# A change to a kernel

A Trainium2 kernel in raw Bass. Each change is traced through the code before it is run; then its result is given, and at the end why.

## The inputs

From the reference program:

~~~python
D_MODEL = 1024
BATCH = 1
SEQ = 512
DEPTH = 1
CHUNK = 64
Q_BLOCK = 128
NORM_EPS = 1e-5
POOL_WIDTH = D_MODEL // 2
POOL_WINDOWS = (2, 4, 8, 16)
POOL_GROUPS = len(POOL_WINDOWS)
POOL_GROUP_DIM = POOL_WIDTH // POOL_GROUPS
DIFF_HEADS = 4
DIFF_HEAD_DIM = 64
DIFF_V_DIM = 2 * DIFF_HEAD_DIM
DIFF_WIDTH = DIFF_HEADS * DIFF_V_DIM
QK_WIDTH = DIFF_HEADS * 2 * DIFF_HEAD_DIM
MIX_WIDTH = POOL_WIDTH + DIFF_WIDTH
IN_WIDTH = POOL_WIDTH + 2 * QK_WIDTH + DIFF_WIDTH
ROT_DIM = DIFF_HEAD_DIM // 4
ROPE_THETA = 500000.0
MEM_LEN = 256
X_HEADS = 4
X_HEAD_DIM = D_MODEL // X_HEADS
N_EXPERTS = 32
TOP_K = 4
D_EXPERT = D_MODEL
SWIGLU_ALPHA = 1.702
SWIGLU_LIMIT = 7.0
EXPERT_BLOCK = 128
HEAD_DIM = 64
RWKV_HEADS = 12
RWKV_WIDTH = RWKV_HEADS * HEAD_DIM
DECAY_LORA = 64
ICLR_LORA = 64
GATE_LORA = 128
ATTN_GROUPS = ((128, 1), (512, 4), (2048, 16))
HEADS_PER_GROUP = 4
ATTN_HEADS = HEADS_PER_GROUP * len(ATTN_GROUPS)
ATTN_WIDTH = ATTN_HEADS * HEAD_DIM
ATTN_BLOCK = 128
def setup_inputs(seed=0):
    out = dict(first_inputs(seed))
    for name, value in second_inputs(seed + 1).items():
        if name != "x":
            out[name + "_2"] = value
    return out
def setup_inputs(seed=0):
    import zlib
    import numpy as np
    out = dict(_drawn_inputs(seed))
    spreads = {}
    factors = {'lambda_k2': 5.774,
     'xattn_norm_g': 8.0,
     'mem_norm_g': 6.171,
     'b_gu': 32.221,
     'b_down': 35.615,
     'g_post_mix_2': 3.784,
     'w2_2': 8.0,
     'lnx_w_2': 4.282,
     'lnx_b_2': 8.0,
     'g_pre_ffn_2': 2.891,
     'g_post_ffn_2': 3.934,
     'ffn_norm_g': 4.378,
     'b_router': 6.622}
    for name, (base, spread) in spreads.items():
        noise = np.random.default_rng([zlib.crc32(name.encode()), seed]).standard_normal(out[name].shape)
        drawn = base * np.exp(spread * noise) if base else spread * noise
        out[name] = __import__('jax').numpy.asarray(drawn.astype(out[name].dtype))
    for name, factor in factors.items():
        out[name] = (out[name] * factor).astype(out[name].dtype)
    return out
~~~

## The kernel

This version passes the check below. Parts that the changes do not touch are left out, as marked.

~~~python
import math
from contextlib import ExitStack, nullcontext
import concourse.bass as bass
from concourse import mybir
from concourse.alu_op_type import AluOpType as ALU
F32 = mybir.dt.float32
F32R = mybir.dt.float32r
BF16 = mybir.dt.bfloat16
I32 = mybir.dt.int32
U32 = mybir.dt.uint32
ACT = mybir.ActivationFunctionType
AX = mybir.AxisListType
P = 128
D = 1024
KD = D // P
S = 512
NT = S // P
MEM = 256
MT = MEM // P
EPS1 = 1e-5
# ... lines 21 to 23 left out
HD = 64
LAM_INIT = 0.2
XH = 4
XD = D // XH
# ... lines 28 to 31 left out
RT = RW // P
# ... lines 33 to 36 left out
SLOT = 2048
NSLOT = 6
UC = 256
# ... lines 40 to 47 left out
NCOLS = sum(n for _, n in COLS.values())
# ... lines 49 to 70 left out
        cols = src.shape[-1] * (src.shape[1] if len(src.shape) == 3 else 1)
        dst = self.buf[:, u % NSLOT, 0:cols]
        return dst.rearrange("p (q n) -> p q n", q=src.shape[1]) if len(src.shape) == 3 else dst
    def load(self, eng, n):
        upto = min(self.next_use + n + NSLOT - 1, self.hold)
        while self.next_load < upto:
            u = self.next_load
            if u >= NSLOT:
                eng.wait_ge(self.used, u - NSLOT + 1)
            eng.dma_start(self.slot(u, self.units[u]), self.units[u]).then_inc(self.landed[u % NSLOT], 16)
            self.next_load += 1
    def take(self, eng, k, cols=UC):
# ... lines 83 to 89 left out
class Machine:
    def __init__(self, nc, ctx, dram, units):
        self.nc, self.dram, self.ctx = nc, dram, ctx
        self.ring = Ring(nc, ctx, units)
        self.psum = ctx.enter_context(nc.psum_tensor("psum", [P, 8, 512], F32))
        self.ps = [self.psum[:, i, :] for i in range(8)]
        self.X = ctx.enter_context(nc.sbuf_tensor("X", [P, NT, D], F32))
        self.cols = ctx.enter_context(nc.sbuf_tensor("cols", [P, NCOLS], F32))
        self.ident = ctx.enter_context(nc.sbuf_tensor("ident", [P, P], F32))
        self.subln = ctx.enter_context(nc.sbuf_tensor("subln_scaled", [P, 1], F32))[:, :]
        self.waited = self.sem("pool_waited")
# ... lines 101 to 106 left out
    def sem(self, name):
        return self.ctx.enter_context(self.nc.semaphore(name))
# ... lines 109 to 113 left out
    def col(self, name, i=0, n=1):
        o, _ = COLS[name]
        return self.cols[:, o + i:o + i + n]
    def const(self, name, more=0):
        o, n = CONST[name]
        return self.dram["consts"][:, o:o + n + more]
    def row(self, name, part=P):
        o, n = ROWS[name]
        return self.dram["rows"][0:1, o:o + n].to_broadcast([part, n])
class Signal:
    def __init__(self, m, name):
        self.sem, self.base = m.named(name)
        self.m, self.name = m, name
    def at(self, n):
        return self.base + n
    def end(self, n):
# ... lines 130 to 147 stand in the diff
    tmp = st.enter_context(nc.sbuf_tensor(m.name("norm_stats"), [P, 4, nt], F32))
    squares, mean, root, scaled, turned, loaded, rowed, stored, whole, rounded = stage_signals(
        m, "norm_squares", "norm_mean", "norm_root", "norm_scaled", "norm_turned", "row_loaded",
# ... lines 151 to 156 left out
    with nc.Block() as block:
        @block.sync
        def _(sp):
            m.ring.load(sp, 0)
        @block.scalar
        def _(act):
            if row is not None:
                act.dma_start(rowb[:, :], row).then_inc(loaded.sem, 16)
            for t in range(nt):
                sink = xn if xn is not src else m.psum[:, 2 * t:2 * t + 2, :].rearrange("p a b -> p (a b)")
                sink = sink[:, t, :] if xn is not src else sink
                nc.scalar.activation(sink, src[:, t, :], ACT.Square,
                                     accum_out=tmp[:, 0, t:t + 1]).then_inc(squares.sem, 1)
# ... lines 170 to 241 left out
            def _(pe):
                for t in range(nt):
                    pe.wait_ge(final.sem, final.at(t + 1))
                    for k in range(KD):
                        last = nc.tensor.transpose(ps[k][:, t * P:(t + 1) * P], xn[:, t, k * P:(k + 1) * P], m.ident[:, :])
                        if t == nt - 1:
                            last.then_inc(turned.sem, 1)
# ... lines 249 to 257 left out
    def __init__(self, m, buffers, ahead=0, widths=None, places=None):
# ... lines 259 to 261 left out
        self.high, self.low = buffers
        self.rounded, self.ready = stage_signals(m, "weights_rounded", "weights_split")
    def parts_of(self, i):
        u, n = self.first + i, SLOT if self.widths is None else self.widths[i]
        high, low = self.places[i][0] if i in self.places else (self.high[:, i % 2, :], self.low[:, i % 2, :])
        return u, self.m.ring.buf[:, u % NSLOT, 0:n], high[:, 0:n], low[:, 0:n]
    def round(self, act, i):
        ring, (u, w, high, low) = self.m.ring, self.parts_of(i)
        act.wait_ge(ring.landed[u % NSLOT], 16 * (u // NSLOT + 1))
        before = self.places[i][1] if i in self.places else i - 2
        if before is not None and before >= 0:
            act.wait_ge(ring.used, self.first + before + 1)
        self.m.nc.scalar.copy(high, w).then_inc(self.rounded.sem, 1)
    def rest(self, dve, i):
        u, w, high, low = self.parts_of(i)
        dve.wait_ge(self.rounded.sem, self.rounded.at(i + 1))
        self.m.nc.vector.tensor_tensor(low, w, high.bitcast(F32), ALU.subtract).then_inc(self.ready.sem, 1)
    def head(self, dve):
        u, w, high, low = self.parts_of(0)
# ... lines 281 to 283 left out
    def take(self, pe, k, cols=UC):
        ring = self.m.ring
# ... lines 286 to 289 left out
        shape = lambda z: z[:, 0:k * cols].rearrange("p (k n) -> p k n", k=k)
        return tuple(shape(z) for z in self.parts_of(i)[2:4])
    def end(self, n):
        self.rounded.end(n), self.ready.end(n)
# ... lines 294 to 302 left out
def split_tiles(m, pe, w, x, ktiles, tiles, i, done, n=S, banks=8):
    for j in range(tiles):
        split_tile(m, w, x, ktiles, j, (i + j) % banks, n).then_inc(done.sem, 1)
def project_first(m, x, split, up, qk, v, y, tabs):
    nc, ps = m.nc, m.ps
    done, freed, loaded, angle, sines, roped, pooled, partner, pool_out, y_rounded = stage_signals(
        m, "tile_done", "tile_freed", "tables_loaded", "angle_step", "sines", "rot_done", "pooled", "partner_used", "pool_done",
        "y_rounded")
# ... lines 311 to 315 left out
    with nc.Block() as block:
        @block.sync
        def _(sp):
            m.ring.load(sp, 8)
# ... lines 320 to 377 left out
        def _(dve):
# ... lines 379 to 429 left out
            for g in range(4):
                V.scalar_tensor_tensor(y_low[:, g, :], ps[4 + g][:, :], m.col("pool_scale", g), y_high[:, g, :].bitcast(F32),
                                       ALU.mult, ALU.subtract)
# ... lines 433 to 460 stand in the diff
    sb = lambda name, shape: st.enter_context(nc.sbuf_tensor(name, shape, F32))
    mask, sc, a, aT = sb("mask_diff", [P, S]), sb("scores", [P, 2, 2, S]), sb("weights", [P, 2, S]), sb("weights_T", [P, 2, S])
    o, sq, stat, small = sb("o", [P, N, P]), sb("o_squares", [P, N, P]), sb("stats", [P, N, 2, 4]), sb("o_stats", [P, 4, N])
    y_high, y_low = y
    loaded, scored, maxed, expd, combined, turned, turned_out, made, out_copied, vs, os_, oturn, y_rounded, squared = stage_signals(
# ... lines 466 to 469 left out
        def _(sp):
            m.ring.load(sp, mod.UNITS)
# ... lines 472 to 594 left out
def add_projection(m, x, split, fetch=None):
    nc, ps = m.nc, m.ps
    done, freed, fetched = stage_signals(m, "tile_done", "tile_freed", "tokens_loaded")
    with nc.Block() as block:
        @block.sync
        def _(sp):
            m.ring.load(sp, 4)
            if fetch is not None:
                sp.dma_start(fetch[0][:, :, :], fetch[1].rearrange("(t p) d -> p t d", p=P)).then_inc(fetched.sem, 16)
                sp.wait_ge(fetched.sem, fetched.at(16))
        @block.tensor
        def _(pe):
            for u in range(4):
                w = split.take(pe, KD)
                for t in range(NT):
                    i = 4 * u + t
                    if i >= 8:
                        pe.wait_ge(freed.sem, freed.at(i - 7))
                    split_token_tile(m, w, x, KD, t, i % 8, t == 0).then_inc(done.sem, 1)
        @block.scalar
        def _(act):
            for u in range(1, 4):
                split.round(act, u)
        @block.vector
        def _(dve):
            for i in range(16):
                if i % 4 == 0 and i < 12:
                    split.rest(dve, i // 4 + 1)
                dve.wait_ge(done.sem, done.at(i + 1))
                z = m.X[:, i % 4, i // 4 * UC:(i // 4 + 1) * UC]
                nc.vector.tensor_tensor(z, ps[i % 8][:, 0:UC], z, ALU.add).then_inc(freed.sem, 1)
    split.end(4), done.end(16), freed.end(16), fetched.end(16 if fetch is not None else 0)
def memory_kv(m, x, split, kT, vm, biases):
    nc, ps = m.nc, m.ps
    done, freed = stage_signals(m, "tile_done", "tile_freed")
    with nc.Block() as block:
        @block.sync
        def _(sp):
            m.ring.load(sp, 8)
        @block.tensor
        def _(pe):
            for u in range(8):
                w = split.take(pe, KD)
                if u >= 4:
                    pe.wait_ge(freed.sem, freed.at(2 * u - 6))
                if u < 4:
                    split_tiles(m, pe, w, x, KD, 2, 2 * u, done, n=MEM)
                    continue
                for t in range(MT):
                    split_token_tile(m, w, x, KD, t, (2 * u + t) % 8, t == 0).then_inc(done.sem, 1)
        @block.gpsimd
        def _(pool):
            biases.split(pool)
        @block.scalar
        def _(act):
            biases.load(act)
            for i in range(16):
                if i % 2 == 0 and i < 14:
                    split.round(act, i // 2 + 1)
                act.wait_ge(done.sem, done.at(i + 1))
                dst = kT[:, i, :] if i < 8 else vm[:, i % 2, (i - 8) // 2 * UC:((i - 8) // 2 + 1) * UC]
                nc.scalar.copy(dst, ps[i % 8][:, 0:UC]).then_inc(freed.sem, 1)
        @block.vector
        def _(dve):
            for u in range(1, 8):
                split.rest(dve, u)
    split.end(8), done.end(16), freed.end(16)
def project_to(m, x, split, dst, tiles):
    nc, ps = m.nc, m.ps
    done, freed = stage_signals(m, "tile_done", "tile_freed")
    with nc.Block() as block:
        @block.sync
        def _(sp):
            m.ring.load(sp, tiles // 2)
        @block.tensor
        def _(pe):
            for u in range(tiles // 2):
                w = split.take(pe, KD)
                if u >= 4:
                    pe.wait_ge(freed.sem, freed.at(2 * u - 6))
                split_tiles(m, pe, w, x, KD, 2, 2 * u, done)
        @block.scalar
        def _(act):
            for i in range(tiles):
                if i % 2 == 0 and i < tiles - 2:
                    split.round(act, i // 2 + 1)
                act.wait_ge(done.sem, done.at(i + 1))
                nc.scalar.copy(dst[:, i, :], ps[i % 8][:, :]).then_inc(freed.sem, 1)
        @block.vector
        def _(dve):
            for u in range(1, tiles // 2):
                split.rest(dve, u)
    split.end(tiles // 2), done.end(tiles), freed.end(tiles)
def cross_attention(m, st, q, kT, vm, o, split):
    nc, ps = m.nc, m.ps
    N = XH * NT
    scale = XD ** -0.5
    sb = lambda name, shape: st.enter_context(nc.sbuf_tensor(name, shape, F32))
    p, pT, stat = sb("x_probs", [P, 4, MEM]), sb("x_probs_T", [P, 2, MT, S]), sb("x_stats", [P, N, 4])
    o_high, o_low = o
    scored, maxed, expd, combined, turned, turned_out, made, out_copied, vs, biased, o_rounded = stage_signals(
        m, "scored", "maxed", "exponentials", "combined", "turned", "turned_copied", "av_done", "av_copied", "soft_step",
        "exp_bias", "y_rounded")
    with nc.Block() as block:
        @block.sync
        def _(sp):
            m.ring.load(sp, 0)
# ... lines 702 to 759 left out
        def _(dve):
            V = nc.vector
            for i in range(N + 5):
# ... lines 763 to 775 left out
                if i >= NT + 4 and (i - 4) % NT == 0:
                    h = (i - 4) // NT - 1
                    for c in range(2):
                        dve.wait_ge(o_rounded.sem, o_rounded.at(2 * h + c + 1))
                        V.tensor_tensor(o_low[:, 2 * h + c, :], ps[6 + c][:, :], o_high[:, 2 * h + c, :].bitcast(F32),
                                        ALU.subtract).then_inc(out_copied.sem, 1)
    scored.end(N), maxed.end(N), expd.end(N), combined.end(N), turned.end(N), turned_out.end(2 * XH)
    made.end(2 * XH), out_copied.end(2 * XH), vs.end(N), biased.end(N), o_rounded.end(2 * XH)
class SplitBiases:
# ... lines 785 to 791 stand in the diff
            act.dma_start(full[E * i:E * i + E, :], m.dram["b_gu"]).then_inc(loaded.sem, 16)
    def split(self, pool):
        Q, full, bias, loaded, step = self.m.nc.gpsimd, self.full, self.bias, self.loaded, self.step
# ... lines 795 to 808 left out
def experts(m, st, lists, members, late, bias, eye, table, hidden):
    nc, ps, ring = m.nc, m.ps, m.ring
    sb = lambda name, shape, dt=F32: st.enter_context(nc.sbuf_tensor(name, shape, dt))
    x = sb("expert_x", [P, D])
    x_high, x_low, h_high, h_low = (sb(n, [P, KD, P], F32R) for n in ("expert_x_high", "expert_x_low", "expert_h_high", "expert_h_low"))
    high, low = sb("weights_high", [P, 4, SLOT], F32R), sb("weights_low", [P, 4, SLOT], F32R)
# ... lines 815 to 820 left out
        h_rounded, h_split, down_done, y_copied, y_stored, sel_g_ready, rounded, ready, onehot, listed = stage_signals(
            m, "index_ready", "x_gathered", "x_turned", "x_rounded", "x_ready", "gu_done", "gate_ready", "gu_freed", "sigmoid_done",
            "h_step", "h_ready", "h_turned", "h_rounded", "h_split", "down_done", "y_copied", "y_stored", "sel_gu_ready",
            "weights_rounded", "weights_split", "rank_onehot", "listed")
# ... lines 825 to 830 left out
    N = UE + DNN - U0
# ... lines 832 to 1073 left out
    nc, ps = m.nc, m.ps
    R0, R1 = CAP // P, S // P
    N = NT * TOPK
    at = lambda kb, name, shape, dt=F32: place.at(kb, f"exit_{name}", shape, dt)
    fetched = [at(32 + 4 * i if i < 15 else 128 + 4 * (i - 15), "fetched", [D]) for i in range(17)]
    xn = [fetched[4 * t if t else 16] for t in range(NT)]
# ... lines 1080 to 1082 left out
    rowb, stat = at(124, "norm_row", [D]), at(140, "norm_stats", [NT, 6])
# ... lines 1084 to 1098 left out
    added, weighed, squares, mean, root, scaled, turned, whole_made, rounded, over_added, diagonal, summed, cleared, dense_turned, dense_copied, shifted, over_tables = stage_signals(
        m, "experts_added", "row_weighed", "norm_squares", "norm_mean", "norm_root", "norm_scaled", "norm_turned",
        "norm_whole", "norm_rounded", "over_added", "gate_diagonal", "rows_summed", "over_cleared", "turned",
        "turned_copied", "shifted", "over_tables")
    landed = [Signal(m, f"fetched{i}") for i in range(N)]
    over_landed = [Signal(m, f"fetched_over{i}") for i in range(4)]
    rows, rows_over = (z.rearrange("e s d -> (e s) d") for z in (table, table_over))
# ... lines 1106 to 1367 left out
        sb = lambda name, shape: st.enter_context(m.nc.sbuf_tensor(m.name(name), shape, F32))
        self.silu_c, self.row, self.ones = sb("silu_c", [P, KD, 32]), sb("mod_row", [P, 2, UC]), sb("mod_ones", [P, 1])
        self.silu, self.made, self.copied, self.turned, self.step, self.cleared = stage_signals(
            m, "silu_done", "mod_made", "mod_copied", "mod_turned", "mod_step", "mod_cleared")
    UNITS = 3 * D // UC
# ... lines 1373 to 1375 left out
    def start(self, act):
        act.wait_ge(self.cleared.sem, self.cleared.at(1))
        self.m.nc.scalar.activation(self.silu_c[:, :, 0], self.m.col("c", 0, KD), ACT.Silu).then_inc(self.silu.sem, 1)
# ... lines 1379 to 1403 left out
        m, V, h = self.m, self.m.nc.vector, self.half
# ... lines 1405 to 1413 left out
def gate_row(m, columns, row):
    nc, ps = m.nc, m.ps
    done, = stage_signals(m, "tile_done")
    with nc.Block() as block:
        @block.sync
        def _(sp):
            m.ring.load(sp, 0)
        @block.tensor
        def _(pe):
            for k in range(KD):
                ins = nc.tensor.matmul(ps[k // 4][:, k % 4 * P:(k % 4 + 1) * P], columns[:, k:k + 1].to_broadcast([P, P]),
                                       m.ident[:, :], start=True, stop=True)
            ins.then_inc(done.sem, 1)
        @block.vector
        def _(dve):
# ... lines 1429 to 1445 stand in the diff
                if j == 0:
                    pe.wait_ge(loaded.sem, loaded.at(48))
                pe.wait_ge(freed.sem, freed.at(j + 1))
                if j >= 4:
                    pe.wait_ge(partner.sem, partner.at(j - 3))
# ... lines 1451 to 1469 left out
        def _(act):
            act.dma_start(rot[:, :], m.const("rot2")).then_inc(loaded.sem, 16)
            act.dma_start(cs[:, :], m.const("cos2")).then_inc(loaded.sem, 16)
            act.dma_start(sn[:, :], m.const("sin2")).then_inc(loaded.sem, 16)
            for i in range(n_qk + n_v):
                if i < n_qk and i % 2 == 0:
# ... lines 1476 to 1481 stand in the diff
                else:
                    u, t = (i - n_qk) // NT, (i - n_qk) % NT
                    nc.scalar.copy(v[:, t, u * UC:(u + 1) * UC], ps[i % 4][:, 0:UC]).then_inc(freed.sem, 1)
        @block.vector
        def _(dve):
            V = nc.vector
            def rope(j):
                dve.wait_ge(roped.sem, roped.at(j + 1))
                V.tensor_tensor(t1[:, :], qk[:, j, :], cs[:, :], ALU.mult).then_inc(step.sem, 1)
                V.tensor_tensor(t2[:, :], ps[4 + j % 4][:, :], sn[:, :], ALU.mult).then_inc(partner.sem, 1)
                dve.wait_ge(step.sem, step.at(2 * j + 1))
                dve.wait_ge(partner.sem, partner.at(j + 1))
                V.tensor_tensor(qk[:, j, :], t1[:, :], t2[:, :], ALU.add).then_inc(step.sem, 1)
# ... lines 1495 to 1501 stand in the diff
            for u in range(4, 9):
                split.rest(dve, u)
                rope(2 * u - 8)
                rope(2 * u - 7)
# ... lines 1506 to 1524 stand in the diff
    def blocks(n):
        return [(g, k0 + b) for g, k0, nb, _ in groups(n) for b in range(nb)]
# ... lines 1527 to 1529 left out
    parts = [len(chunks(i % NT)) for i in range(N)]
    before = [sum(parts[:i]) for i in range(N + 1)]
# ... lines 1532 to 1540 stand in the diff
            def scores(i, b):
                u = 3 * i + b
                if u >= 2:
                    pe.wait_ge(masked.sem, masked.at(u - 1))
# ... lines 1545 to 1574 left out
            for i in range(N + 2):
                mod.products(pe, 2 * i)
                for b in range(3):
# ... lines 1578 to 1585 left out
                        outputs(i - 2)
                    if b == 1:
# ... lines 1588 to 1595 stand in the diff
                if i < N:
                    w = len(blocks(i % NT)) * P
                    act.wait_ge(maxed.sem, maxed.at(i + 1))
                    for h in range(2):
                        nc.scalar.activation(sc[:, i % 2, h, 0:w], sc[:, i % 2, h, 0:w], ACT.Exp, bias=stat[:, i, 0, h:h + 1],
# ... lines 1601 to 1608 stand in the diff
                        c = before[a] + k
                        if k == parts[a] // 2:
                            mod.copy(act, 2 * i + 1)
                        act.wait_ge(turned.sem, turned.at(c + 1))
                        nc.scalar.copy(pT[a % 2][h][:, q * P:(q + w) * P], ps[4 + c % 2][:, 0:w * P]).then_inc(turned_out.sem, 1)
                else:
                    mod.copy(act, 1)
            act.wait_ge(out_copied.sem, out_copied.at(N))
            act.dma_start(kept, oT[:, :, :].rearrange("p a s -> p (a s)")).then_inc(stored.sem, 16)
            act.wait_ge(stored.sem, stored.at(16))
        @block.vector
# ... lines 1620 to 1626 stand in the diff
                    if i >= 2:
                        dve.wait_ge(turned.sem, turned.at(before[i - 1]))
                    for b, (g, k0, nb, at) in enumerate(groups(n)):
                        u = 3 * i + b
                        dve.wait_ge(scored.sem, scored.at(u + 1))
# ... lines 1632 to 1645 left out
                if i >= 2:
                    a = i - 2
                    p, n = a // NT, a % NT
                    dve.wait_ge(made.sem, made.at(a + 1))
                    V.tensor_copy(oT[:, p, n * P:(n + 1) * P], ps[6][:, 0:P]).then_inc(out_copied.sem, 1)
# ... lines 1651 to 1658 stand in the diff
    raw, wa, sq = sb("shift_in", [P, 2, 1 + S]), sb("low_rank_in", [P, S]), sb("kk_squares", [P, S])
    bonus_out = sb("bonus_out", [P, S])
    w2a2, heads, reset = sb("w2a2", [P, RW]), sb("heads", [P, P]), sb("reset", [P, S])
    sw, cs, before, a, W, Winv, Wprev, t1 = [m.X[:, i // 2, i % 2 * S:(i % 2 + 1) * S] for i in range(8)]
    loaded, done, freed, low_rank, shifted, tanhed, rated, decayed, scanned, squared, rooted, raised, product, \
        summed, totalled, step, pair_done, stored = stage_signals(
            m, "tables_loaded", "tile_done", "tile_freed", "low_rank_done", "shifted", "tanh_done", "rates_done",
# ... lines 1666 to 1669 left out
    N = len(mu)
    with nc.Block() as block:
        @block.sync
        def _(sp):
            m.ring.load(sp, N // 2)
# ... lines 1675 to 1750 left out
        def _(dve):
            Z = nc.vector
# ... lines 1753 to 1814 left out
    nc, ps = m.nc, m.ps
    ring = m.ring.buf[:, :, :].rearrange("p a b -> p (a b)")
    x = m.X[:, :, :].rearrange("p t d -> p (t d)")
    first, ahead = m.ring.next_use % NSLOT * SLOT, 3
# ... lines 1819 to 1835 left out
    X, BK, XT = [carve(ring, "slots", H12, HD) for _ in range(3)]
# ... lines 1837 to 1841 left out
    tmp = carve(ring, "slots", RT, HD)
# ... lines 1843 to 1848 left out
    sb = lambda name, shape: st.enter_context(nc.sbuf_tensor(name, shape, F32))
    g2, bonus_in, stat = sb("g2", [P, RW]), sb("bonus", [P, RT, S]), sb("y_stats", [P, 5, H12])
# ... lines 1851 to 1916 left out
        def _(sp):
            sp.wait_ge(loaded.sem, loaded.at(160))
            sp.dma_start(g2[:, :], m.dram["g2"]).then_inc(spilled.sem, 16)
            sp.dma_start(bonus_in[:, :, :].rearrange("p j s -> p (j s)"), bonus).then_inc(spilled.sem, 16)
            sp.wait_ge(a_freed.sem, a_done("GT", NT - 1, 1))
            sp.wait_ge(d_freed.sem, d_done("XT", NT - 1, LV - 1, G - 1))
            m.ring.hold = m.ring.next_use + ahead
            m.ring.load(sp, 0)
# ... lines 1925 to 2327 left out
        def _(sp):
            m.ring.load(sp, 12)
            sp.wait_ge(loaded.sem, loaded.at(32))
# ... lines 2331 to 2396 left out
        def _(sp):
            m.ring.load(sp, KF)
        @block.tensor
        def _(pe):
            for i in range(KF):
                w = split.take(pe, KD)
                if i >= 4:
                    pe.wait_ge(freed.sem, freed.at(i - 3))
                split_tiles(m, pe, w, x, KD, 2, 2 * i, done)
        @block.scalar
        def _(act):
            for i in range(KF):
                if i + 1 < KF:
                    split.round(act, i + 1)
                act.wait_ge(done.sem, done.at(2 * i + 1))
                if i >= 2:
                    act.wait_ge(freed.sem, freed.at(i - 1))
                nc.scalar.activation(s[:, i % 2, :], ps[2 * i % 8][:, :], ACT.Silu).then_inc(silu.sem, 1)
        @block.vector
        def _(dve):
            for i in range(KF):
                if i + 1 < KF:
                    split.rest(dve, i + 1)
                dve.wait_ge(silu.sem, silu.at(i + 1))
                dve.wait_ge(done.sem, done.at(2 * i + 2))
                nc.vector.tensor_tensor(F[:, i, :], s[:, i % 2, :], ps[(2 * i + 1) % 8][:, :], ALU.mult).then_inc(freed.sem, 1)
# ... lines 2423 to 2431 left out
        def _(sp):
            m.ring.load(sp, N)
# ... lines 2434 to 2451 left out
        def _(act):
            for u in range(N):
                split.round(act, u)
                nc.scalar.copy(F_high[:, u % 2, :, :], F[:, 2 * u:2 * u + 2, :]).then_inc(rounded.sem, 1)
            for t in range(NT):
                act.wait_ge(done.sem, done.at(t + 1))
                nc.scalar.copy(z[:, t, 0:512], ps[2 * t][:, :])
        @block.vector
        def _(dve):
            for u in range(N):
                split.rest(dve, u)
                dve.wait_ge(rounded.sem, rounded.at(u + 1))
                nc.vector.tensor_tensor(F_low[:, u % 2, :, :], F[:, 2 * u:2 * u + 2, :],
                                        F_high[:, u % 2, :, :].bitcast(F32), ALU.subtract).then_inc(parted.sem, 1)
            for t in range(NT):
                dve.wait_ge(done.sem, done.at(t + 1))
                nc.vector.tensor_copy(z[:, t, 512:1024], ps[2 * t + 1][:, :])
# ... lines 2469 to 2481 left out
class Room:
    def __init__(self, m, st, name, kbytes, base=None):
        self.m, self.base = m, m.nc.sbuf_base if base is None else base
        if st is not None:
            st.enter_context(m.nc.sbuf_tensor(name, [P, kbytes * 256], F32))
    def at(self, kbytes, name, shape, dt=F32):
        return self.m.nc.alloc_sbuf_tensor_at(self.m.name(name), [P] + list(shape), dt, offset=self.base + int(kbytes * 1024))
    def pair(self, kbytes, name, n):
        return tuple(self.at(kbytes + 2 * n * i, f"{name}_{part}", [n, S], F32R) for i, part in enumerate(("high", "low")))
def weight_parts(m, st):
    return tuple(st.enter_context(m.nc.sbuf_tensor(m.name(n), [P, 2, SLOT], F32R)) for n in ("w_high", "w_low"))
# ... lines 2493 to 2505 left out
        def _(sp):
            m.ring.load(sp, 4)
# ... lines 2508 to 2618 left out
class Slots:
    def __init__(self, m, place, idf, oh, rank, tot, gates, slots, flag, dense):
# ... lines 2621 to 2627 stand in the diff
        def step_(ins):
            n[0] += 1
# ... lines 2630 to 2649 left out
def project_and_route(m, o, split, place, top, hidden):
    nc, ps = m.nc, m.ps
    eye, gates, members = top
    xn, hT = [place(4 * i, "xn", [D]) for i in range(2)], [place(8 + 4 * i, "hT", [KD, P]) for i in range(2)]
    row, sink, wr, br = place(16, "row", [D]), place(20, "sink", [2, 512], BF16), place(22, "w_router", [KD, E]), place(23, "b_router", [E])
# ... lines 2655 to 2658 left out
    cst, cstf, chosen = place(29, "triangle", [2, P], BF16), place(12, "triangle_f", [2, P]), place(29.5, "chosen", [NT, E], BF16)
    rank, v8, i8, idf = place(29.75, "ranks", [NT, E]), place(30.25, "top8", [NT, 8]), place(30.375, "top8_i", [NT, 8], U32), place(30.5, "top8_f", [NT, 8])
# ... lines 2661 to 2667 stand in the diff
    with nc.Block() as block:
        @block.sync
        def _(sp):
            sp.dma_start(cstf[:, :, :].rearrange("p a b -> p (a b)"), m.const("before", P)).then_inc(loaded.sem, 16)
            sp.dma_start(iota[:, :], m.const("iota")).then_inc(loaded.sem, 16)
# ... lines 2673 to 2840 left out
            step.end(n[0])
    split.end(4), done.end(4 * NT), loaded.end(LOADS), added.end(2 * NT), squares.end(2 * NT), mean.end(2 * NT), root.end(NT)
# ... lines 2843 to 2848 stand in the diff
    gu = lambda e: [dram["w_gu"][e, k * P:(k + 1) * P, :] for k in range(GUN)]
    down = lambda e: [dram["w_down"][e, k * 2 * P:(k + 1) * 2 * P, :].rearrange("(c p) n -> p c n", p=P) for k in range(DNN)]
# ... lines 2851 to 2860 left out
def program(nc, dram, upto=99):
    with ExitStack() as ctx:
        m = Machine(nc, ctx, dram, plan(dram))
        neglam = ctx.enter_context(nc.sbuf_tensor("neglam", [P, 1], F32))
        m.ring.hold = len(m.ring.units) - (KF // 2 + KF + 4 + 12)
# ... lines 2866 to 2872 stand in the diff
        moe = ctx.enter_context(ExitStack())
        bias = new(moe, "bias", [96, 2 * D], BF16)
# ... lines 2875 to 2877 left out
        with ExitStack() as st:
            y_room = Room(m, st, "y_room", 32)
            y = y_room.pair(0, "y", KD)
            qk, v = new(st, "qk", [P, 8, S]), new(st, "v", [P, NT, 512])
            with ExitStack() as st2:
                x = pair(st2, "hT", KD)
# ... lines 2884 to 2890 stand in the diff
                    rot_a, rot_b = (y_room.at(16 + 2 * i, n, [S]) for i, n in enumerate(("rot_a", "rot_b")))
                    tabs = (rot_a[:, :].bitcast(I32), rot_b, angle, sin, cos, half, y_room.at(24, "rcount", [4 * S]),
                            y_room.at(20, "w_pool", [4, P]), y_room.at(8, "rot", [P + 1]), y_room.at(9, "window", [2, 16 + S]),
# ... lines 2894 to 2901 stand in the diff
                with ExitStack() as st3:
                    diff_attention(m, st3, qk, v, neglam[:, 0:1], y, Modulation(m, st3, cols2, 0), split)
                add_projection(m, y, split, (mem, dram["mem"]))
        if upto < 3: return finish(m)
        with ExitStack() as st:
# ... lines 2907 to 2909 left out
            with ExitStack() as st2:
                xn, memT = new(st2, "mem_n", [P, MT, D]), pair(st2, "mem_T", KD, MEM)
# ... lines 2912 to 2915 left out
            with ExitStack() as st2:
                split = Split(m, weight_parts(m, st2))
                xn = q[:, :, :].rearrange("p k s -> p (k s)").rearrange("p (t d) -> p t d", t=NT)
# ... lines 2919 to 2923 left out
            hidden = nc.dram_tensor("hidden", (S, D), F32).ap()
            with ExitStack() as st2:
# ... lines 2926 to 2932 left out
                lists, ranked = project_and_route(m, x, split, place, (eye, gates, members), hidden)
# ... lines 2934 to 2937 left out
        table = nc.dram_tensor("expert_table", (E, CAP, D), F32).ap()
        table_over = nc.dram_tensor("expert_table_over", (E, S - CAP, D), F32).ap()
        with ExitStack() as st:
# ... lines 2941 to 2943 left out
            weights = tuple(mix_place.at(92 + 16 * i, f"w_{n}", [2, SLOT], F32R) for i, n in enumerate(("high", "low")))
            split = Split(m, weights)
            Z, rr = mix_place.at(32, "final_row", [NT, D]), mix_place.at(140.125, "final_scales", [NT, 2])
# ... lines 2947 to 2950 left out
        with ExitStack() as st:
            room = Room(m, st, "mix_room", 124)
# ... lines 2953 to 2965 stand in the diff
                with ExitStack() as st3:
                    rwkv_inputs(m, st3, x, split, R, K, V, KA, B, wend, pg, kept["bonus"])
# ... lines 2968 to 2999 left out
        def _(sp):
            for u in range(max(0, m.ring.next_load - NSLOT), m.ring.next_load):
                sp.wait_ge(m.ring.landed[u % NSLOT], 16 * (u // NSLOT + 1))
# ... lines 3003 to 3085 left out
~~~

## The check

Each version is built for the chip and then run in the instruction-level simulator with its race detector on. The run must end, and the outputs must be finite and agree with the reference within bounds. A version can fail by a data race, a semaphore race, a deadlock, NaN or inf, wrong values, a read of memory that it has not written, or a refusal by the build. The simulator fills memory that was never written with NaN and refuses most reads of bytes that still belong to an earlier tile.

## Change 1, to the kernel above

~~~diff
--- before.py
+++ after.py
@@ -130,18 +130,6 @@
         self.m.counts[self.name] = self.base + n
 def stage_signals(m, *names):
     return [Signal(m, n) for n in names]
-def start(m):
-    nc = m.nc
-    loaded = Signal(m, "loaded")
-    with nc.Block() as block:
-        @block.sync
-        def _(sp):
-            sp.dma_start(m.X[:, :, :], m.dram["x"].rearrange("(t p) d -> p t d", p=P)).then_inc(loaded.sem, 16)
-            sp.dma_start(m.cols[:, :], m.dram["cols"]).then_inc(loaded.sem, 16)
-            sp.dma_start(m.ident[:, :], m.const("ident")).then_inc(loaded.sem, 16)
-            m.ring.load(sp, 0)
-            sp.wait_ge(loaded.sem, loaded.at(48))
-    loaded.end(48)
 def norm(m, st, src, nt, eps, xn, width=D, row=None, gate=None, dst=None, parts=None, scale=None, shift=None,
          spill=None, out=None, split=None):
     nc, ps = m.nc, m.ps
@@ -433,28 +421,6 @@
             angle.end(n[0])
     split.end(8), done.end(20), freed.end(20), loaded.end(64), sines.end(2), pooled.end(4), partner.end(8)
     roped.end(8), pool_out.end(4), y_rounded.end(4)
-def lambda_column(m, st, neglam):
-    nc = m.nc
-    rows = st.enter_context(nc.sbuf_tensor("lambda_rows", [P, 2, 2, HD], F32))
-    tmp = st.enter_context(nc.sbuf_tensor("lambda_tmp", [P, 8], F32))
-    loaded, step, exps = stage_signals(m, "row_loaded", "lambda_step", "lambda_exp")
-    with nc.Block() as block:
-        @block.sync
-        def _(sp):
-            sp.dma_start(rows[:, :, :, :].rearrange("p a b d -> p (a b d)"), m.row("lambdas")).then_inc(loaded.sem, 16)
-        @block.scalar
-        def _(act):
-            act.wait_ge(step.sem, step.at(2))
-            nc.scalar.activation(tmp[:, 2:4], tmp[:, 0:2], ACT.Exp).then_inc(exps.sem, 1)
-        @block.vector
-        def _(dve):
-            dve.wait_ge(loaded.sem, loaded.at(16))
-            nc.vector.tensor_tensor(rows[:, :, 0, :], rows[:, :, 0, :], rows[:, :, 1, :], ALU.mult).then_inc(step.sem, 1)
-            dve.wait_ge(step.sem, step.at(1))
-            nc.vector.tensor_reduce(tmp[:, 0:2], rows[:, :, 0, :], AX.X, ALU.add).then_inc(step.sem, 1)
-            dve.wait_ge(exps.sem, exps.at(1))
-            nc.vector.scalar_tensor_tensor(neglam, tmp[:, 3:4], -LAM_INIT, tmp[:, 2:3], ALU.add, ALU.subtract)
-    loaded.end(16), step.end(2), exps.end(1)
 def diff_attention(m, st, qk, v, neglam, y, mod, split):
     nc, ps = m.nc, m.ps
     N = DH * NT
@@ -785,7 +751,7 @@
     def __init__(self, m, st, bias):
         self.m, self.bias = m, bias
         self.full = st.enter_context(m.nc.sbuf_tensor("bias_full", [96, 2 * D], F32))
-        self.loaded, self.step = stage_signals(m, "biases_loaded", "bias_step")
+        self.loaded, self.step = stage_signals(m, "biases_loaded", "small_step")
     def load(self, act):
         m, full, loaded = self.m, self.full, self.loaded
         for i in range(3):
@@ -1429,17 +1395,22 @@
             dve.wait_ge(done.sem, done.at(1))
             nc.vector.tensor_copy(row, m.psum[:, 0:2, :].rearrange("p a b -> p (a b)"))
     done.end(1)
-def project_attention(m, st, x, split, qk, v, Z, rr):
+def project_attention(m, st, x, split, qk, v, Z, rr, masks, kept_X):
     nc, ps = m.nc, m.ps
     sb = lambda name, shape, dt=F32: st.enter_context(nc.sbuf_tensor(name, shape, dt))
     rot, cs, sn, t1, t2 = sb("rot2", [P, P]), sb("cos2", [P, S]), sb("sin2", [P, S]), sb("rot2_a", [P, S]), sb("rot2_b", [P, S])
     done, freed, loaded, step, partner, roped = stage_signals(
         m, "tile_done", "tile_freed", "tables_loaded", "rope_step", "partner_used", "rot_done")
+    X_stored, masks_loaded, scaled = stage_signals(m, "X_stored", "row_loaded", "norm_scaled")
     n_qk, n_v = 2 * RT, 3 * NT
     with nc.Block() as block:
         @block.sync
         def _(sp):
+            for b, name in zip(masks, ("mask_mod4", "mask_mod16", "mask_band")):
+                sp.dma_start(b[:, :], m.const(name)).then_inc(masks_loaded.sem, 16)
             m.ring.load(sp, 9)
+            sp.wait_ge(masks_loaded.sem, masks_loaded.at(48))
+            sp.wait_ge(X_stored.sem, X_stored.at(16))
         @block.tensor
         def _(pe):
             def turn(j):
@@ -1476,6 +1447,9 @@
                     split.round(act, i // 2 + 1)
                 elif i >= n_qk and (i - n_qk) % NT == 0 and i + NT < n_qk + n_v:
                     split.round(act, RT + (i - n_qk) // NT + 1)
+                if i == 4:
+                    act.wait_ge(scaled.sem, scaled.at(NT))
+                    act.dma_start(kept_X, m.X[:, :, :].rearrange("p a b -> p (a b)")).then_inc(X_stored.sem, 16)
                 act.wait_ge(done.sem, done.at(i + 1))
                 if i < n_qk:
                     nc.scalar.copy(qk[:, i, :], ps[i % 4][:, :]).then_inc(freed.sem, 1)
@@ -1495,7 +1469,7 @@
                 dve.wait_ge(step.sem, step.at(2 * j + 2))
             split.rest(dve, 1)
             for t in range(NT):
-                V.tensor_scalar(m.X[:, t, :], Z[:, t, :], rr[:, t, 0:1], None, ALU.mult)
+                V.tensor_scalar(m.X[:, t, :], Z[:, t, :], rr[:, t, 0:1], None, ALU.mult).then_inc(scaled.sem, 1)
             for u in range(2, 4):
                 split.rest(dve, u)
             dve.wait_ge(loaded.sem, loaded.at(48))
@@ -1506,19 +1480,18 @@
             rope(10)
             rope(11)
     split.end(9)
-    done.end(n_qk + n_v), freed.end(n_qk + n_v), loaded.end(48), step.end(2 * n_qk), partner.end(n_qk), roped.end(n_qk)
-def dilated_attention(m, st, qk, v, oT, kept, kept_X, mod, split, room):
+    X_stored.end(16), masks_loaded.end(48), scaled.end(NT), done.end(n_qk + n_v), freed.end(n_qk + n_v), loaded.end(48), step.end(2 * n_qk), partner.end(n_qk), roped.end(n_qk)
+def dilated_attention(m, st, qk, v, oT, kept, masks, mod, split, room):
     nc, ps = m.nc, m.ps
     N = 2 * NT
     sb = lambda name, shape, dt=F32: st.enter_context(nc.sbuf_tensor(name, shape, dt))
-    masks = [sb("mask4", [P, S]), sb("mask16", [P, S]), sb("mask_band", [P, 2 * P])]
     sc, stat = room[0], sb("dil_stats", [P, N, 3, 2])
     flat = m.X[:, :, :].rearrange("p t d -> p (t d)")
     W = 10 * P
     pT = [[flat[:, 0:W], flat[:, W:2 * W]], [flat[:, 2 * W:3 * W], room[1][:, :]]]
-    loaded, scored, masked, maxed, expd, combined, turned, turned_out, made, out_copied, vs, stored, X_stored = stage_signals(
-        m, "tables_loaded", "scored", "masked", "maxed", "exponentials", "combined", "turned", "turned_copied", "av_done",
-        "av_copied", "soft_step", "rows_stored", "X_stored")
+    scored, masked, maxed, expd, combined, turned, turned_out, made, out_copied, vs, stored = stage_signals(
+        m, "scored", "masked", "maxed", "exponentials", "combined", "turned", "turned_copied", "av_done",
+        "av_copied", "soft_step", "rows_stored")
     def groups(n):
         b = min(2, n + 1)
         return [(1, 0, n + 1, 0), (2, 0, n + 1, n + 1), (0, n + 1 - b, b, 2 * (n + 1))]
@@ -1532,9 +1505,7 @@
     with nc.Block() as block:
         @block.sync
         def _(sp):
-            sp.dma_start(kept_X, m.X[:, :, :].rearrange("p a b -> p (a b)")).then_inc(X_stored.sem, 16)
             m.ring.load(sp, mod.UNITS)
-            sp.wait_ge(X_stored.sem, X_stored.at(16))
         @block.tensor
         def _(pe):
             T = nc.tensor
@@ -1588,8 +1559,6 @@
                         mod.products(pe, 2 * i + 1)
         @block.scalar
         def _(act):
-            for b, name in zip(masks, ("mask_mod4", "mask_mod16", "mask_band")):
-                act.dma_start(b[:, :], m.const(name)).then_inc(loaded.sem, 16)
             mod.start(act)
             for i in range(N + 1):
                 mod.copy(act, 2 * i)
@@ -1601,8 +1570,6 @@
                                              accum_out=stat[:, i, 1, h:h + 1]).then_inc(expd.sem, 1)
                 if i >= 1:
                     a = i - 1
-                    if a == 0:
-                        act.wait_ge(X_stored.sem, X_stored.at(16))
                     if a >= 2:
                         act.wait_ge(made.sem, made.at(a - 1))
                     for k, (h, q, w) in enumerate(chunks(a % NT)):
@@ -1620,7 +1587,6 @@
         def _(dve):
             V = nc.vector
             mod.clear(dve)
-            dve.wait_ge(loaded.sem, loaded.at(48))
             for i in range(N + 2):
                 if i < N:
                     n = i % NT
@@ -1651,8 +1617,8 @@
                 if i == N:
                     split.head(dve)
             mod.finish(dve)
-    loaded.end(48), scored.end(3 * N), masked.end(3 * N), maxed.end(N), expd.end(2 * N), combined.end(2 * N)
-    turned.end(before[N]), turned_out.end(before[N]), made.end(N), out_copied.end(N), vs.end(N), stored.end(16), X_stored.end(16)
+    scored.end(3 * N), masked.end(3 * N), maxed.end(N), expd.end(2 * N), combined.end(2 * N)
+    turned.end(before[N]), turned_out.end(before[N]), made.end(N), out_copied.end(N), vs.end(N), stored.end(16)
 def rwkv_inputs(m, st, x, split, R, K, V, KA, B, wend, pg, bonus):
     nc, ps = m.nc, m.ps
     sb = lambda name, shape, dt=F32: st.enter_context(nc.sbuf_tensor(name, shape, dt))
@@ -2621,7 +2587,7 @@
         self.m, self.tables, self.dense = m, (idf, oh, rank, tot, gates, slots, flag), dense
         self.shares = place(10, "gate_shares", [NT, TOPK, E])
         self.sf, self.so, self.of = place(0, "slots_f", [NT, TOPK]), place(0.125, "slots_pair", [2, NT, TOPK]), place(0.375, "over", [1])
-        self.step, = stage_signals(m, "route_step")
+        self.step, = stage_signals(m, "small_step")
     def make(self, dve):
         V, (idf, oh, rank, tot, gates, slots, flag), sf, so, of = self.m.nc.vector, self.tables, self.sf, self.so, self.of
         n = [0]
@@ -2661,7 +2627,7 @@
     lg, tot, stat, sm = place(30.625, "logits", [E]), place(30.75, "totals", [E]), place(30.875, "stats", [NT, 5]), place(31, "gate_tmp", [2, NT])
     done, loaded, added, squares, mean, root, scaled, even_stored, odd_stored, turned, copied, logit, parted, step, exps, ranked, scored, onehot, listed = stage_signals(
         m, "tile_done", "tables_loaded", "norm_rowed", "norm_squares", "norm_mean", "norm_root", "norm_scaled", "norm_stored", "rows_stored", "norm_turned",
-        "turned_copied", "logits_done", "x_parted", "route_step", "gate_exp", "ranked", "scored", "rank_onehot", "listed")
+        "turned_copied", "logits_done", "x_parted", "small_step", "small_exp", "ranked", "scored", "rank_onehot", "listed")
     half = lambda h: slice(512 * h, 512 * h + 512)
     stored = (even_stored, odd_stored)
     LOADS = 16 * 7
@@ -2843,6 +2809,71 @@
     scaled.end(2 * NT), even_stored.end(8 * NT), odd_stored.end(8 * NT), turned.end(2 * NT), copied.end(2 * NT), logit.end(NT), parted.end(NT), exps.end(2)
     ranked.end(NT), scored.end(NT + 1), onehot.end(1), listed.end(1)
     return (ix, oc, iota, tok), (idf, oh, rank, tot)
+def first_norm(m, st, xn, parts, scale, split, neglam):
+    nc, ps = m.nc, m.ps
+    sb = lambda name, shape: st.enter_context(nc.sbuf_tensor(name, shape, F32))
+    rows, tmp, stat = sb("lambda_rows", [P, 2, 2, HD]), sb("lambda_tmp", [P, 4]), sb("norm_stats", [P, 4, NT])
+    high, low = parts
+    loaded, row_loaded, step, exps, squares, mean, root, scaled, turned, rounded = stage_signals(
+        m, "loaded", "row_loaded", "small_step", "small_exp", "norm_squares", "norm_mean", "norm_root", "norm_scaled", "norm_turned",
+        "norm_rounded")
+    fetched = [Signal(m, f"x_fetched{t}") for t in range(NT)]
+    with nc.Block() as block:
+        @block.sync
+        def _(sp):
+            sp.dma_start(rows[:, :, :, :].rearrange("p a b d -> p (a b d)"), m.row("lambdas")).then_inc(row_loaded.sem, 16)
+            for t in range(NT):
+                sp.dma_start(m.X[:, t, :], m.dram["x"][t * P:(t + 1) * P, :]).then_inc(fetched[t].sem, 16)
+                if t == 0:
+                    sp.dma_start(m.ident[:, :], m.const("ident")).then_inc(loaded.sem, 16)
+                    sp.dma_start(m.cols[:, :], m.dram["cols"]).then_inc(loaded.sem, 16)
+            m.ring.load(sp, 0)
+        @block.tensor
+        def _(pe):
+            pe.wait_ge(loaded.sem, loaded.at(32))
+            for t in range(NT):
+                pe.wait_ge(scaled.sem, scaled.at(t + 1))
+                for k in range(KD):
+                    last = nc.tensor.transpose(ps[k][:, t * P:(t + 1) * P], xn[:, t, k * P:(k + 1) * P], m.ident[:, :])
+                    if t == NT - 1:
+                        last.then_inc(turned.sem, 1)
+        @block.scalar
+        def _(act):
+            act.wait_ge(step.sem, step.at(2))
+            nc.scalar.activation(tmp[:, 2:4], tmp[:, 0:2], ACT.Exp).then_inc(exps.sem, 1)
+            for t in range(NT):
+                act.wait_ge(fetched[t].sem, fetched[t].at(16))
+                nc.scalar.activation(xn[:, t, :], m.X[:, t, :], ACT.Square, scale=1.0 / 32, accum_out=stat[:, 0, t:t + 1]).then_inc(squares.sem, 1)
+                act.wait_ge(mean.sem, mean.at(2 * t + 1))
+                nc.scalar.activation(stat[:, 2, t:t + 1], stat[:, 1, t:t + 1], ACT.Sqrt).then_inc(root.sem, 1)
+            split.round(act, 0)
+            for k in range(KD):
+                act.wait_ge(turned.sem, turned.at(k + 1))
+                nc.scalar.activation(high[:, k, :], ps[k][:, :], ACT.Identity, scale=scale[:, k:k + 1]).then_inc(rounded.sem, 1)
+        @block.vector
+        def _(dve):
+            V = nc.vector
+            dve.wait_ge(row_loaded.sem, row_loaded.at(16))
+            V.tensor_tensor(rows[:, :, 0, :], rows[:, :, 0, :], rows[:, :, 1, :], ALU.mult).then_inc(step.sem, 1)
+            dve.wait_ge(step.sem, step.at(1))
+            V.tensor_reduce(tmp[:, 0:2], rows[:, :, 0, :], AX.X, ALU.add).then_inc(step.sem, 1)
+            dve.wait_ge(exps.sem, exps.at(1))
+            V.scalar_tensor_tensor(neglam, tmp[:, 3:4], -LAM_INIT, tmp[:, 2:3], ALU.add, ALU.subtract)
+            for t in range(NT):
+                dve.wait_ge(squares.sem, squares.at(t + 1))
+                V.tensor_scalar(stat[:, 1, t:t + 1], stat[:, 0, t:t + 1], EPS1, None, ALU.add).then_inc(mean.sem, 1)
+                dve.wait_ge(root.sem, root.at(t + 1))
+                V.reciprocal(stat[:, 3, t:t + 1], stat[:, 2, t:t + 1]).then_inc(mean.sem, 1)
+                dve.wait_ge(mean.sem, mean.at(2 * t + 2))
+                V.tensor_scalar(xn[:, t, :], m.X[:, t, :], stat[:, 3, t:t + 1], None, ALU.mult).then_inc(scaled.sem, 1)
+            split.rest(dve, 0)
+            for k in range(KD):
+                dve.wait_ge(rounded.sem, rounded.at(k + 1))
+                V.scalar_tensor_tensor(low[:, k, :], ps[k][:, :], scale[:, k:k + 1], high[:, k, :].bitcast(F32), ALU.mult, ALU.subtract)
+    loaded.end(32), row_loaded.end(16), step.end(2), exps.end(1), squares.end(NT), mean.end(2 * NT), root.end(NT), scaled.end(NT)
+    turned.end(KD), rounded.end(KD)
+    for z in fetched:
+        z.end(16)
 def plan(dram):
     tiled = lambda name, n0, n1: [dram[name][u] for u in range(n0, n1)]
     units = tiled("w_in", 0, 8) + tiled("w_ada", 0, 12) + tiled("w_out", 0, 4) + tiled("w_ckv", 0, 8) + tiled("w_cq", 0, 4) + tiled("w_co", 0, 4)
@@ -2866,7 +2897,6 @@
         kept = {n: nc.dram_tensor(f"kept_{n}", (P, w), F32).ap() for n, w in (
             ("X", NT * D), ("oT", 2 * S), ("bonus", RT * S))}
         cols2 = ctx.enter_context(nc.sbuf_tensor("modulation", [P, 6, KD], F32))
-        start(m)
         new = lambda st, name, shape, dt=F32: st.enter_context(nc.sbuf_tensor(name, shape, dt))
         pair = lambda st, name, n, w=S: (new(st, f"{name}_high", [P, n, w], F32R), new(st, f"{name}_low", [P, n, w], F32R))
         mix_place = Room(m, None, "mix_place", 0)
@@ -2884,7 +2914,7 @@
                 split = Split(m, weight_parts(m, st2))
                 xn = y_room.at(0, "xn", [NT, D])
                 with ExitStack() as st3:
-                    norm(m, st3, m.X, NT, EPS1, xn, parts=x, scale=m.col("attn_norm_g", 0, 8), split=split)
+                    first_norm(m, st3, xn, x, m.col("attn_norm_g", 0, 8), split, neglam[:, :])
                 with ExitStack() as st3:
                     flat = mem[:, :, :].rearrange("p a b -> p (a b)")
                     angle, sin, cos, half = (flat[:, i * S:(i + 1) * S] for i in range(4))
@@ -2894,8 +2924,6 @@
                             rot_a, rot_b)
                     up = new(st3, "pooled_in", [P, 4, 16 + S])
                     project_first(m, x, split, up, qk, v, y, tabs)
-            with ExitStack() as st2:
-                lambda_column(m, st2, neglam[:, :])
             if upto < 2: return finish(m)
             with ExitStack() as st2:
                 split = Split(m, weight_parts(m, st2), ahead=Modulation.UNITS)
@@ -2953,13 +2981,15 @@
             assert room.base == mix_place.base
             R, B, K, V, KA = (room.at(32 + 12 * i, f"rwkv_{n}", [RT, S]) for i, n in enumerate(("r", "b", "k", "v", "ka")))
             qk, v = room.at(56, "dil_qk", [2 * RT, S]), room.at(80, "dil_v", [NT, RW])
-            with ExitStack() as st2:
-                project_attention(m, st2, x, split, qk, v, Z, rr)
-            split = Split(m, weights, ahead=Modulation.UNITS)
-            with ExitStack() as st2:
-                oT = new(st2, "dil_oT", [P, 2, S])
-                dilated_attention(m, st2, qk, v, oT, kept["oT"], kept["X"], Modulation(m, st2, cols2, 1), split,
-                                  (room.at(32, "dil_scores", [2, 2, 10 * P]), room.at(100, "dil_probs_T", [10 * P])))
+            with ExitStack() as st_masks:
+                masks = [new(st_masks, "mask4", [P, S]), new(st_masks, "mask16", [P, S]), new(st_masks, "mask_band", [P, 2 * P])]
+                with ExitStack() as st2:
+                    project_attention(m, st2, x, split, qk, v, Z, rr, masks, kept["X"])
+                split = Split(m, weights, ahead=Modulation.UNITS)
+                with ExitStack() as st2:
+                    oT = new(st2, "dil_oT", [P, 2, S])
+                    dilated_attention(m, st2, qk, v, oT, kept["oT"], masks, Modulation(m, st2, cols2, 1), split,
+                                      (room.at(32, "dil_scores", [2, 2, 10 * P]), room.at(100, "dil_probs_T", [10 * P])))
             if upto < 6: return finish(m)
             with ExitStack() as st2:
                 wend, pg = new(st2, "rwkv_wend", [P, RT, 8]), new(st2, "rwkv_gate_in", [P, S])
~~~

### Trace

1. Hunks in order.
- `start` removed: it loaded `m.X`, `m.cols`, `m.ident` and the ring, and waited for 48.
- `lambda_column` removed.
- `SplitBiases` step renamed to `small_step`.
- `project_attention`: takes `masks, kept_X`; three signals added, three mask DMAs, an X store at `i == 4`, and an increment on the X scaling.
- `dilated_attention`: mask tensors, mask loads, the X store and their waits removed.
- `Slots` and routing: `route_step` becomes `small_step`, `gate_exp` becomes `small_exp`.
- `first_norm` added: rows, tmp, stat, `xn`, banks 0 to 7, split parts, `neglam`.
- `program`: calls replaced, and the masks allocated in `st_masks` around both attention stages.

2. Does anything read X, cols or ident before they land, now that the 48-wait is gone? ACT waits `fetched[t].at(16)`, one semaphore per X tile, so no partial count of another DMA can satisfy it. DVE reads `m.X[:, t, :]` after `squares.at(t + 1)`, which follows that wait. PE waits `loaded.at(32)`, the full sum of the ident and cols DMAs. ACT reads `scale[:, k:k + 1]`, a slice of cols, only after `turned.at(k + 1)`, incremented by PE after its 32-wait. DVE reads it after `rounded`. Every DMA except the ring's has a full-count waiter before the block ends.

3. Can the lambda chain hang or read stale bytes? The row DMA raises `row_loaded` to 16. The DVE product makes step 1 and is waited for, and the reduce makes step 2. ACT waits 2, then writes `tmp[:, 2:4]`, which fits width 4. DVE waits `exps` at 1 and writes `neglam`. ACT needs nothing else first and DVE needs only ACT's Exp, so there is no cycle. `neglam` is next read by `diff_attention`, blocks later.

4. Norm loop, t=0: ACT squares x/32 into `xn[:, 0, :]`; the sum is sum(x²)/1024, the mean over D. DVE adds EPS1, so mean=1. ACT waits 1, takes Sqrt, root=1. DVE takes the reciprocal, mean=2, waits 2, and writes `xn[:, 0, :]` after the ACT write it already waited for. t=1: ACT waits mean 3, which DVE posts after squares 2. t=3: waits 7, then 8, so `mean.end(8)` agrees. The same-engine read of `stat[:, 3]` has its own wait, which the Trainium skill's page "VectorE: DVE Perf Modes" requires.

5. PSUM: PE at t=3 writes `ps[k]`, incrementing `turned` for each k, total 8. ACT reads bank k after `turned.at(k+1)`, when PE has moved to bank k+1. Could DVE and ACT collide? DVE reads bank k after `rounded.at(k+1)`, while ACT is at bank k+1 or later. The PSUM rule of the Trainium skill (PSUM — Partial Sum Buffer) concerns the same bank and quadrant, so these are apart. Matmuls complete in issue order, so the t=3 increment covers earlier t on that bank.

6. Ring and split: `m.ring.load(sp, 0)` still loads the first five units, as `start` did. `split.round(act, 0)` waits for the unit's own landed semaphore; `before` is -2, so no used-wait. `split.rest(dve, 0)` waits for `weights_rounded` at 1, posted by ACT after its t loop, which needs DVE only through mean 7. DVE reaches `rest` after its t loop, so neither blocks the other. `x` is the high/low F32R pair, passed as `parts`.

7. Names: `first_norm` uses `small_step` and ends it at 2 before any later stage starts. `SplitBiases` works inside `memory_kv`; its end call is in lines left out. `Slots` and routing already shared one name, so their relation is unaltered. Distinct names removed: lambda_step, lambda_exp, bias_step, route_step, gate_exp. Added: small_step, small_exp and four x_fetched. That is a net growth of one; the total cannot be formed. The plain tensor name "norm_stats" sits beside `m.name("norm_stats")`, whose definition is left out.

8. `project_attention`, X store: DVE runs `split.rest(dve, 1)`, fed by ACT's round at i=0, then four scalings, giving scaled=4. ACT at i=4 has rounded units 1, 2 and 3 and waits scaled 4. Does DVE need ACT beyond i=4 before that? The only prior wait is `rounded` for unit 1, posted at i=0. The DMA therefore reads finished X. Rope writes only `qk`, `t1` and `t2`, so X stays unwritten in this block, and sp waits `X_stored` at 16 before the barrier. The later ACT writes of `pT` into `flat` of X come in the next block, so dropping `if a == 0` loses no order.

9. Masks: three DMAs raise `row_loaded` by 48 and sp waits the full 48 in the producing block. The names and order (mod4, mod16, band) match the old ones. The widths 512, 512 and 256 are retained. DVE in the next block is ordered by the block end, so the removed `loaded.at(48)` has a substitute.

10. Do the masks overlap fixed-address tensors? The room spans 124 KiB. `rr` lies at `mix_place.at(140.125, ...)`, above it, and is read in this block. Stack from 124: masks 2+2+1=5 KiB to 129, rot2 0.5 to 129.5, then cos2, sin2, t1 and t2 at 2 each, to 137.5. This stays 2.625 KiB below `rr`. `Z` at 32 to 48 is clear of qk at 56 to 80 and v at 80 to 92; weights occupy 92 to 124. Scores at 32 to 52 are written only in the next stage, after `Z` is dead.

11. Space: the 13.5 KiB above the room in `project_attention` is under `rwkv_inputs`, whose printed tensors take over 15 KiB on the same room. The first stage adds about 1 KiB where `pooled_in` of 8.25 KiB later stands, so no new peak arises there.

12. Forecast: no fault found in the printed lines. The riskiest new access is the masks' placement beneath `rr`, closed by 137.5 against 140.125; next is the store of X, closed by `scaled.at(NT)` and `X_stored.at(16)`. The residual risk is the semaphore total and the `norm_stats` name, both resting on lines left out. The version should pass.

Verdict before the run: it passes the check (chance of passing: 86 in 100).

### Result

The version passed the check. It also gave the right result on a Trainium2 chip.

## Why change 1 passed

A near version failed with a data race:

~~~text
RaceCondition: Single-core race (core 0)
WRITE(X) without proper synchronization with prior op READ(X) that updates X_stored to 16, but this WRITE only waited on X_stored >= 0. The prior op is SDMA packets on HWDGE queue of SP (qSPDynamicHW) engines 0,1,2,3,4,5,6,7,8,9,10,11,12,13,14,15 (#453 on engine 0).
Prior Instruction I-6948 :  SP DMACopy out=[dt.float32@kept_X_set:[[4096, 128], [1, 4096]]] in=[dt.float32@X_set:[[4096, 128], [1, 4096]]] queue=qSPDynamicHW mode=Copy oob_is_err=True cce_op=AluOpType.bypass single_packet=False ant_dge_precooked=True  update:S[X_stored]+=16
[cut]
~~~

From that version to this one:

~~~diff
--- before.py
+++ after.py
@@ -1402,5 +1402,5 @@
     done, freed, loaded, step, partner, roped = stage_signals(
         m, "tile_done", "tile_freed", "tables_loaded", "rope_step", "partner_used", "rot_done")
-    X_stored, masks_loaded = stage_signals(m, "X_stored", "row_loaded")
+    X_stored, masks_loaded, scaled = stage_signals(m, "X_stored", "row_loaded", "norm_scaled")
     n_qk, n_v = 2 * RT, 3 * NT
     with nc.Block() as block:
@@ -1409,5 +1409,4 @@
             for b, name in zip(masks, ("mask_mod4", "mask_mod16", "mask_band")):
                 sp.dma_start(b[:, :], m.const(name)).then_inc(masks_loaded.sem, 16)
-            sp.dma_start(kept_X, m.X[:, :, :].rearrange("p a b -> p (a b)")).then_inc(X_stored.sem, 16)
             m.ring.load(sp, 9)
             sp.wait_ge(masks_loaded.sem, masks_loaded.at(48))
@@ -1449,4 +1448,7 @@
                 elif i >= n_qk and (i - n_qk) % NT == 0 and i + NT < n_qk + n_v:
                     split.round(act, RT + (i - n_qk) // NT + 1)
+                if i == 4:
+                    act.wait_ge(scaled.sem, scaled.at(NT))
+                    act.dma_start(kept_X, m.X[:, :, :].rearrange("p a b -> p (a b)")).then_inc(X_stored.sem, 16)
                 act.wait_ge(done.sem, done.at(i + 1))
                 if i < n_qk:
@@ -1468,5 +1470,5 @@
             split.rest(dve, 1)
             for t in range(NT):
-                V.tensor_scalar(m.X[:, t, :], Z[:, t, :], rr[:, t, 0:1], None, ALU.mult)
+                V.tensor_scalar(m.X[:, t, :], Z[:, t, :], rr[:, t, 0:1], None, ALU.mult).then_inc(scaled.sem, 1)
             for u in range(2, 4):
                 split.rest(dve, u)
@@ -1479,5 +1481,5 @@
             rope(11)
     split.end(9)
-    X_stored.end(16), masks_loaded.end(48), done.end(n_qk + n_v), freed.end(n_qk + n_v), loaded.end(48), step.end(2 * n_qk), partner.end(n_qk), roped.end(n_qk)
+    X_stored.end(16), masks_loaded.end(48), scaled.end(NT), done.end(n_qk + n_v), freed.end(n_qk + n_v), loaded.end(48), step.end(2 * n_qk), partner.end(n_qk), roped.end(n_qk)
 def dilated_attention(m, st, qk, v, oT, kept, masks, mod, split, room):
     nc, ps = m.nc, m.ps
~~~

The easiest place to break was the store of X, now issued in the block that also writes X. DVE fills it with `V.tensor_scalar(m.X[:, t, :], Z[:, t, :], rr[:, t, 0:1], None, ALU.mult).then_inc(scaled.sem, 1)`. At `i == 4` ACT runs `act.wait_ge(scaled.sem, scaled.at(NT))` before `act.dma_start(kept_X, ...)`, so all four writes are complete before the store reads. Afterwards `sp.wait_ge(X_stored.sem, X_stored.at(16))` holds the block open until the DMA has landed, before the next stage writes `pT` into X.

The near version issued the same store from SP just before `m.ring.load(sp, 9)`, with no `scaled` signal. Its message names a READ(X) by the DMA that raises `X_stored` to 16, and a WRITE(X) that waited only for `X_stored >= 0`. That write is likely one of the four `tensor_scalar` calls; the message is cut before naming it. It could also have stored X before scaling.

The deciding rule comes from the message and the code: a DMA that reads a buffer needs an order against each engine write to the bytes that it reads. Before the change, the end of the `project_attention` block stood between these writes and the store.

The trace in hindsight. The forecast was right. Step 8 decided it: four scalings reach the wait at `i == 4`, DVE needs only the round of unit 1 before them, and SP waits for the full 16. The recounts hold: 5 + 0.5 + 8 KiB above 124 gives 137.5, which is 2.625 below 140.125; semaphore names grow by 6 minus 5; `mean` ends at 8. The passing result settles the doubts left open in steps 7 and 12, the semaphore total and the tensor name `norm_stats`. Step 7 rested on left-out lines for these, and step 10 took the stack to start at 124 with part of the allocations left out. Step 12 put the mask placement above the X store, which the near version shows to be the sharper risk.

To carry over. When a DMA store moves into the block that still writes its source, check that the issuing queue waits for the last write's increment, and that the store's full count is waited for before the source is reused.
